# Encoder block with neighbourhood and sliding-window attention, gating and a feed-forward network

A Trainium2 kernel in Tile, and a series of changes to it. Each change is traced through the code, then its result is given.

The kernel normalises 1024 tokens into `hT`, kept as a high and a low part, and projects them to queries, keys, values and gates with three matmuls for each product. The projections are generators that yield before each matmul; `pump` advances them and counts down the entries of `later`, and `flush` runs the entries whose count has expired. `steps` weaves these projections between the four stages of attention: `part_a` forms the scores, `part_e` takes exponentials, `part_l` splits and transposes the probabilities, and `part_c` multiplies by V. Under `tc.manual_schedule` the named engines keep the order of the code, while waits between engines and the hand-over of tile slots follow from the recorded accesses. The gate and feed-forward products that follow combine seven partial products per block, and the output is normalised at the end.

## The inputs

The reference program's inputs, by name, type and shape:

~~~text
x: float32 [1, 1024, 1024]
ln0_g: float32 [1024]
ln0_b: float32 [1024]
w_in: float32 [1, 1024, 4352]
b_in: float32 [1, 4352]
na_rpb: float32 [1, 8, 15, 31]
swa_sink: float32 [1, 8]
w_branch_na: float32 [1, 512, 1024]
w_branch_swa: float32 [1, 512, 1024]
w_out: float32 [1, 1024, 1024]
b_out: float32 [1, 1024]
ln1_g: float32 [1, 1024]
ln1_b: float32 [1, 1024]
w_ff1: float32 [1, 1024, 4096]
b_ff1: float32 [1, 4096]
w_ff2: float32 [1, 4096, 1024]
b_ff2: float32 [1, 1024]
ln2_g: float32 [1, 1024]
ln2_b: float32 [1, 1024]
~~~

## The kernel

This version passes the check below. Parts that the changes do not touch are left out, as marked.

~~~python
import math
from contextlib import ExitStack
import numpy as np
import concourse.bass as bass
import concourse.tile as tile
from concourse import mybir
from concourse._compat import with_exitstack
F32 = mybir.dt.float32
F32R = mybir.dt.float32r
F16 = mybir.dt.float16
AF = mybir.ActivationFunctionType
ALU = mybir.AluOpType
P = 128
D = 1024
S = 1024
NK = D // P
GW = 64
ROWS = S // GW
NCG = 8
DFF = 4096
ALPHA = 2.0 ** 0.25
EPS = 1e-5
NEG = -1e30
C_QK = 0
C_V = 8
C_QB = 12
C_KB = 16
C_VB = 17
C_G = 18
# ... lines 30 to 34 left out
C_R = 98
C_S = 146
N_PAR = 154
B_V = 8
N_AHEAD = 4
D_W = 6, 12
D_NA = 4
D_ROPE = 4, 22, 8
D_ROPE2 = 4, 40, 4
LAG = 3
LAG2 = 1
HB = 2
D_V = 20
P_SCALE = 32768.0
V_TOP = 16384.0
V_MIN = 1e-25
C_LAG = 1
LO_ON = (2, 3, 4, 5), (1, 3, 5)
RS = 3, 3.5, 4.5, 5.5
HI_AT = -1
PREP = 5, 6, 7, 8, 8, 9, 11, 12, 13, 14, 15, 17
HI_ACT = (2, 3, 4, 5), ()
ST0=2
NO_DVE = ()
NO0=4
N_GATES = (2,), (3,), (4,), (), (5, 6, 7)
SPLIT = .25, .45
W_ON = 'v'
CNT = 48, 72
N_PRE = 188
WARM = 18, 4, 4, 2, 0, 4
TAIL = 16
TC = {}
MANUAL = {mybir.EngineType.PE, mybir.EngineType.Activation, mybir.EngineType.DVE, mybir.EngineType.Pool,
          mybir.EngineType.SP}
NQ = 4
STEPS = ((1, "a"), (2, "b"), (6, "a"), (5, "c"), (7, "a"), (3, "c"), (4, "a"))
N_HEAD = 4
PSB = dict(mm=2, s=2, t=2, o=2)
SWAP = [(i + 8) % 16 if i < 16 else i for i in range(32)]
@with_exitstack
def encoder_block(ctx, tc, x, w_in, w_br, w_out, w_ff1, w_ff2, par, rows, rpbp,
                  ident_d, masks_d, rope_d, out):
    nc = tc.nc
    PE, ACT, DVE, POOL = nc.tensor, nc.scalar, nc.vector, nc.gpsimd
    def b32(ap):
        return ap.bitcast(F32)
    cp = ctx.enter_context(tc.tile_pool(name="const", bufs=1))
    r3p = ctx.enter_context(tc.tile_pool(name="r3p", bufs=1))
    r1x, wx = ExitStack(), ExitStack()
    r1p = r1x.enter_context(tc.tile_pool(name="r1p", bufs=1))
    wp = wx.enter_context(tc.tile_pool(name="wp", bufs=3))
    pp = ctx.enter_context(tc.tile_pool(name="pp", bufs=2, space=bass.MemoryType.PSUM))
    dp = ctx.enter_context(tc.tile_pool(name="dp", bufs=1, space=bass.MemoryType.DRAM))
    pstags = ("mm", "s", "t", "o")
    def psum(tag):
        return pp.tile([P, 512], F32, tag=tag, name=f"ps_{tag}", bufs=PSB[tag])
    mhalf = cp.tile([P, 1], F32, name="mhalf")
    POOL.memset(mhalf, -0.5)
    def row_bc(i):
        return rows[i].partition_broadcast(P)
    xn1_d = dp.tile([NCG, P, D], F32, name="xn1_d")
    rr_d = dp.tile([4, D], F32, name="rr_d")
    xr0_d = dp.tile([NCG, P, D], F32, name="xr0_d")
    xr_d = dp.tile([NCG, P, D], F32, name="xr_d")
    us_d = [dp.tile([7, P, 4, 512], F32, name=f"us_d{g}") for g in range(NQ)]
    sg_d = dp.tile([8, 2, 2, P, 512], F32, name="sg_d")
    rl_d = dp.tile([8, 16, P], F32, name="rl_d")
    xv = x.rearrange("(g t) d -> g t d", g=NCG)
    ov = out.rearrange("(g t) d -> g t d", g=NCG)
    def ln_stats(z, pool, tag, rstd=True):
        st = pool.tile([P, 2, 6], F32, tag=tag + "st", name="st", bufs=2)
        mv = pool.tile([P, 4], F32, tag=tag + "mv", name="mv", bufs=3)
        for i in range(2):
            DVE.bn_stats(out=st[:, i, :], in_=z[:, i * 512:(i + 1) * 512])
        DVE.bn_aggr(out=mv[:, 0:2], in_=st)
        DVE.tensor_scalar(out=mv[:, 2:3], in0=mv[:, 1:2], scalar1=EPS, scalar2=None, op0=ALU.add)
        if rstd:
            ln_rstd(mv)
        return mv
    def ln_rstd(mv):
        POOL.tensor_tensor(out=mv[:, 3:4], in0=mv[:, 2:3], in1=mhalf, op=ALU.pow)
    n_w = [0, 2]
    def w_pair(shape=(P, 8, P)):
        i = n_w[0] % n_w[1]
        n_w[0] += 1
        return [wp.tile(list(shape), F32R, tag=f"{t}{i}", name=t, bufs=1) for t in ("whi", "wlo")]
    W_ENG = dict(v=DVE, p=POOL)[W_ON]
    def dma_w(src):
        raw = wp.tile([P, 8, P], F32, tag="raw", name="raw", bufs=2)
        nc.sync.dma_start(raw, src)
        return raw
    hT = r1p.tile([P, 2, NK, S], F32R, tag="r1", name="hT")
    ln = r3p.tile([P, 8, D], F32, tag="r3", name="ln")
    cp.tile([P, 8], F32, name="pad")
    padp = ctx.enter_context(tc.tile_pool(name="padp", bufs=1, side="right"))
    padp.tile([P, 88], F32, name="pad")
    x1p = ctx.enter_context(tc.tile_pool(name="x1p", bufs=1, side="right", reuse_waits="tile"))
    actx = ExitStack()
    ap = actx.enter_context(tc.tile_pool(name="ap", bufs=2, reuse_waits="tile"))
    def normalise(z, mv):
        POOL.tensor_scalar(out=mv[:, 2:3], in0=mv[:, 0:1], scalar1=mv[:, 3:4], scalar2=-1.0,
                           op0=ALU.mult, op1=ALU.mult)
        ACT.activation(z, z, AF.Identity, bias=mv[:, 2:3], scale=mv[:, 3:4])
    def ln0_load(half):
# ... lines 140 to 146 left out
    ident = cp.tile([P, P], F32, name="ident")
    nc.scalar.dma_start(ident, ident_d)
    prm = cp.tile([P, N_PAR], F32, name="prm")
    nc.sync.dma_start(prm, par)
    snk8 = cp.tile([P, 8], F32, name="snk8")
    def residual_rows():
        t = cp.tile([P, 4, 8], F32, name="rrow")
        for i, (x_, b_) in enumerate(((0, None), (1, 2), (3, None), (4, 5))):
            src = prm[:, C_R + 8 * x_:C_R + 8 * x_ + 8]
            POOL.tensor_scalar(out=t[:, i, :], in0=src, scalar1=ALPHA, scalar2=None, op0=ALU.mult)
            if b_ is not None:
                POOL.tensor_tensor(out=t[:, i, :], in0=t[:, i, :], in1=prm[:, C_R + 8 * b_:C_R + 8 * b_ + 8], op=ALU.add)
        nc.sync.dma_start(rr_d.rearrange("r (p j) -> p r j", j=8), t)
    r01 = x1p.tile([P, 2, D], F32, tag="m", name="r01")
    def residual0(n):
        m = n // 2
        if n % 2 == 0 and m < 4:
            z, ns = ln[:, m // 2, m % 2 * 512:(m % 2 + 1) * 512], slice(m % 2 * 512, (m % 2 + 1) * 512)
            for r, op in enumerate((ALU.mult, ALU.add)):
                DVE.tensor_tensor(out=z, in0=z, in1=r01[:, r, ns], op=op)
        elif n % 2 == 0 and m < 4 + NCG:
            nc.sync.dma_start(xr0_d[m - 4], ln[:, m - 4, :])
    ln_mv = {}
    def ln0_stats(g):
        ln_mv[g] = ln_stats(ln[:, g, :], cp, "l0", False)
# ... lines 172 to 182 left out
    zero = ap.tile([P, 512], F32R, tag="q", name="zero", bufs=3)
    DVE.memset(b32(zero), 0.0)
    idle_ps = psum("mm")
    def warm(n):
        for _ in range(n):
            PE.matmul(idle_ps, zero[:, 0:P], zero, start=True, stop=True)
    ln_ps = {}
    def ln0_bank(half, k):
        ln_ps[half, k] = psum(("t", "s", "o")[(half * NK + k) % 3])
    def ln0_t(half, k, g):
        PE.transpose(ln_ps[half, k][:, g * P:(g + 1) * P], ln[:, half * 4 + g, k * P:(k + 1) * P], ident)
    def ln0_turn(half, k):
# ... lines 195 to 197 left out
        t = ap.tile([P, 512], F32, tag=tag, name="t", bufs=dict(pl=2, pt=3).get(tag, 1))
# ... lines 199 to 206 left out
    def h_perm(part, k, half):
        return hT[:, part, k, half * 512:(half + 1) * 512]
    def nat(t, half):
        return t.rearrange("p (r g c) -> p g r c", g=NCG, c=8)[:, half * 4:half * 4 + 4]
    def grp(t):
        return t.rearrange("p (g r c) -> p g r c", r=ROWS, c=8)
    def gemm3(ps, w, act, nk=NK, k0=0, first=True, last=True):
        hi, lo = w
        for k in range(nk):
# ... lines 216 to 219 left out
    def gemm3_steps(ps, w, act):
        hi, lo = w[:2]
        for k in range(NK):
            for i, (a, b) in enumerate(((hi, 0), (hi, 1), (lo, 0))):
                yield
                PE.matmul(ps, a[:, k, :], act(b, k), start=(k == 0 and i == 0), stop=(k == NK - 1 and i == 2))
    later = []
    def defer(*fns, pe=False, early=False):
        later.append([fns[0], fns[1:], pe, early])
    def flush(pe=True, early=False):
        for e in list(later):
            if e[0] <= 0 and (pe or not e[2]) and (e[3] or not early):
                later.remove(e)
                e[1][0]()
                if e[1][1:]:
                    defer(*e[1][1:], early=e[3])
    def v_tile(store):
        both = ap.tile([P, 4096], F16, tag="vv", name="vv")
        sc = cp.tile([P, 4], F32, tag="vsc", name="vsc", bufs=3)
        vv = both[:, 2048:4096].rearrange("p (h c f) -> p h c f", h=2, c=8)
        store.append((vv, sc))
        return both, sc
    def v_split(both, sc, vf, then=None):
        a, b = both[:, 0:2048], both[:, 2048:4096]
        m = vf.rearrange("p (c t) -> p c t", c=8)
        hi, lo = (a.rearrange("p (c i t) -> p c i t", c=8, i=2)[:, :, i, :] for i in range(2))
        def scale():
            DVE.reduce_max(out=sc[:, 0:1], in_=vf, axis=mybir.AxisListType.X, apply_absolute_value=True)
            DVE.tensor_scalar(out=sc[:, 1:2], in0=sc[:, 0:1], scalar1=V_MIN, scalar2=1.0 / V_TOP,
                              op0=ALU.max, op1=ALU.mult)
            DVE.reciprocal(out=sc[:, 2:3], in_=sc[:, 1:2])
        def high():
            ACT.activation(hi, m, AF.Copy, bias=0.0, scale=sc[:, 2:3])
            if then:
                then()
        def low():
            DVE.scalar_tensor_tensor(out=lo, in0=m, scalar=sc[:, 2:3], in1=hi, op0=ALU.mult, op1=ALU.subtract)
        def turn():
            for h in range(2):
                nc.sync.dma_start_transpose(b[:, h * 1024:(h + 1) * 1024].rearrange("p (n f) -> p n f", f=64),
                                            a[h * 64:(h + 1) * 64])
        defer(4, scale, 4, high, 5, low, 8, turn)
    def proj_v(w, bias, store):
        both, sc = v_tile(store)
        vf = wp.tile([P, S], F32, tag="whi2", name="vf", bufs=1)
        for half in range(2):
            ps = psum("mm")
            yield from gemm3_steps(ps, w, lambda part, k: h_perm(part, k, half))
            def evac(ps=ps, half=half):
                ACT.activation(vf[:, half * 512:(half + 1) * 512], ps, AF.Identity, bias=bias, scale=1.0)
                if half == 1:
                    v_split(both, sc, vf)
            defer(0, evac)
    swa_sc = []
    def proj_swa_v(w, bias, store):
        both, sc = v_tile(store)
        vf = wp.tile([P, S], F32, tag="whi2", name="vf", bufs=1)
        def spread():
            t = ap.tile([P, 2], F32, tag="vs2", name="vs2", bufs=1)
            swa_sc.append(t)
            for i in range(2):
                for j in range(2):
                    ACT.copy(t[j * 64:(j + 1) * 64, i:i + 1], sc[i * 64:(i + 1) * 64, 1:2])
        for half in range(2):
            ps = psum("mm")
            yield from gemm3_steps(ps, w, lambda part, k: h_perm(part, k, half))
            def evac(ps=ps, half=half):
                ACT.activation(nat(vf, half), grp(ps), AF.Identity, bias=bias, scale=1.0)
                if half == 1:
                    v_split(both, sc, vf, spread)
            defer(0, evac)
    def cols(c0):
        return w_in[B_V + (c0 - 1024) // P]
    def cols_na(h):
        return w_in[h]
    def proj_na_qk(h, w, store):
        q = ap.tile([P, S], F32R, tag="q", name="q", bufs=3)
        kh = ap.tile([P, S], F32R, tag="kh", name="kh")
        kl = ap.tile([P, S], F32R, tag="kl", name="kl")
        store.append((q, kh, kl))
        bq, bk = prm[0:64, C_QK + h:C_QK + h + 1], prm[64:P, C_QK + h:C_QK + h + 1]
        for half in range(2):
            cs = slice(half * 512, (half + 1) * 512)
            ps = psum("mm")
            yield from gemm3_steps(ps, w, lambda part, k: h_perm(part, k, half))
            def evac(cs=cs, ps=ps):
                ACT.activation(q[0:64, cs], ps[0:64, :], AF.Identity, bias=bq, scale=1.0)
                ACT.activation(kh[64:P, cs], ps[64:P, :], AF.Identity, bias=bk, scale=1.0)
                ACT.activation(kh[0:64, cs], ps[64:P, :], AF.Identity, bias=bk, scale=1.0)
            def evac2(cs=cs, ps=ps):
# ... lines 310 to 313 left out
                DVE.tensor_copy(kl[0:64, cs], b32(kl[64:P, cs]))
            defer(0, lambda: (evac(), defer(D_NA, evac2, early=step_now[0] >= 32)), early=True)
    mk = ap.tile([P, 640], F32, tag="mk", name="mk", bufs=1)
    bd = ap.tile([P, 384], F32, tag="x1", name="bd")
    rt = ap.tile([P, 2, S], F32, tag="vv", name="rt")
    def na_bias(h):
        tb = ap.tile([P, 16, 3, 8], F32, tag="x2", name="tb", bufs=1)
        nc.sync.dma_start(tb.rearrange("p a g c -> p (a g c)"), rpbp[h])
        POOL.tensor_scalar(out=tb, in0=tb, scalar1=8.0, scalar2=None, op0=ALU.mult)
        bm = ap.tile([P, 896], F32, tag="x1", name="bm")
        for o, g0, n, m in ((0, 0, 3, mk[:, 0:384]), (384, 1, 2, mk[:, 384:640]), (640, 0, 2, mk[:, 384:640])):
# ... lines 325 to 329 left out
        def bias_of(j):
            return bm[:, 384:640] if j == 0 else bm[:, 640:896] if j == 7 else bm[:, 0:384]
# ... lines 332 to 335 left out
    def rope_step(p):
        if rope_ops:
            j = cp.tile([P, 1], F32, tag="junk", name="junk", bufs=2)
            POOL.tensor_copy(j, p)
            rope_ops.pop(0)()
            if len(rope_ops) % 5 == 1:
                rope_ops.pop(0)()
                if rope_ops:
                    defer(8, rope_ops.pop(0))
    def rope(ps, bias, half, then, late=D_ROPE):
        cs = slice(half * 512, (half + 1) * 512)
        b = []
        def evac():
            tag = ("x2", "wlo2")[n_rope[0] % 2]
            n_rope[0] += 1
            b.append((ap if tag == "x2" else wp).tile([P, 512], F32, tag=tag, name="qf", bufs=1))
            ACT.activation(b[0], ps, AF.Identity, bias=bias, scale=1.0)
        def turn():
            qf = b[0]
            qs = []
            def shuffle():
                qs.append(ap.tile([P, 512], F32, tag="vt", name="qs", bufs=1))
                DVE.stream_shuffle(qs[0], qf, SWAP)
            ops = [shuffle,
                   lambda: POOL.tensor_tensor(out=qf, in0=qf, in1=rt[:, 0, cs], op=ALU.mult),
                   lambda: POOL.tensor_tensor(out=qs[0], in0=qs[0], in1=rt[:, 1, cs], op=ALU.mult),
                   lambda: POOL.tensor_tensor(out=qf, in0=qf, in1=qs[0], op=ALU.add),
                   lambda: defer(4 if in_steps else late[1], lambda: hi(qf), late[2], lambda: lo(qf))]
            if in_steps:
                rope_ops.extend(ops)
                if len(rope_ops) == 5:
                    rope_ops.pop(0)()
            else:
                for op in ops:
                    op()
        hi, lo = then
        defer(0, evac, late[0], turn)
    def proj_swa_k(w, store):
        khs = [ap.tile([P, S], F32R, tag="kh", name="kh") for _ in range(2)]
        kls = [ap.tile([P, S], F32R, tag="kl", name="kl") for _ in range(2)]
# ... lines 376 to 391 left out
    def proj_swa_q(hp, w, store):
        qs = [ap.tile([P, S], F32R, tag="q", name="q", bufs=3) for _ in range(2)]
# ... lines 394 to 407 left out
    def band(j):
        return bd[:, 128:384] if j == 0 else bd[:, 0:256] if j == 7 else bd
    def gate_w(gi, f):
        return cols(2304 + gi * D + f * P)
    def gate_half(i, w, half):
# ... lines 413 to 415 left out
        def evac():
            s_ = wp.tile([P, 512], F32, tag="wlo2" if i == 1 else "whi2", name="sa", bufs=1)
            ACT.activation(s_, ps, AF.Identity, bias=prm[:, C_G + gi * 8 + f:C_G + gi * 8 + f + 1], scale=1.0)
            nc.sync.dma_start(sg_d[f, gi, half], s_)
        defer(0, evac)
    def gate_ahead(i):
        def both(w):
            yield from gate_half(i, w, 0)
            yield from gate_half(i, w, 1)
        return gate_w(i % 2, 8 - N_AHEAD + i // 2), both
    def blocks(todo):
        todo = list(todo)
        got = {}
        def fetch(j):
# ... lines 430 to 434 left out
            def split_lo():
                if len(got[j]) == 2:
                    got[j].append(0)
                    W_ENG.tensor_tensor(out=got[j][1], in0=raw, in1=b32(got[j][0]), op=ALU.subtract)
            def both():
                split_hi()
                split_lo()
            defer(D_W[0], split_hi, D_W[1], split_lo)
            return both
        force = {0: fetch(0)}
        yield
        for j, (_, run) in enumerate(todo):
# ... lines 447 to 449 left out
            yield from run(got[j])
    swa_kv, swa_v, swa_q, na_qk, na_v = [], [], [], [], []
    class Head:
        def __init__(self, n):
            self.n = n
            self.pairs = {}
        def get(self):
            n = self.n
            if n < 8:
                khs, kls = swa_kv[0]
                return (swa_q[n], khs[n // 4], kls[n // 4]), swa_v[0], n // 4, band, n, 4 + n // 2, (n % 2) * 64
            h = n - 8
            return na_qk[h], na_v[h // 2], h % 2, na_bias_of[h], None, h // 2, (h % 2) * 64
    na_bias_of = {}
    heads = [Head(n) for n in range(16)]
    sums_l, sums_s = {}, {}
    def part_a(s):
        hd, t = heads[s // 4], s % 4
        (q, kh, kl), _, _, bias_of, sink_h, o_chunk, o_row = hd.get()
        if t == 0 and o_row == 0:
            sums_l[o_chunk] = ap.tile([P, 2, 8], F32, tag="sl", name="sl", bufs=3)
            if sink_h is not None:
                sums_s[o_chunk] = ap.tile([P, 2, 8], F32, tag="sk", name="sk", bufs=3)
        st = ap.tile([P, 4], F32, tag="st", name="st", bufs=4)
        e = ap.tile([P, 768], F32, tag="ss", name="ss", bufs=2)
        tiles, at = [], 0
        for i in range(2):
            j = 2 * t + i
            c0, c1 = max(j - 1, 0), min(j + 2, 8)
            n = (c1 - c0) * P
            ps = psum(("s", "t")[i])
            PE.matmul(ps[:, :n], q[:, j * P:(j + 1) * P], kh[:, c0 * P:c1 * P], start=True, stop=False)
            PE.matmul(ps[:, :n], q[:, j * P:(j + 1) * P], kl[:, c0 * P:c1 * P], start=False, stop=True)
            DVE.tensor_tensor_reduce(out=e[:, at:at + n], in0=ps[:, :n], in1=bias_of(j), scale=1.0, scalar=NEG,
                                     op0=ALU.add, op1=ALU.max, accum_out=st[:, i:i + 1])
            tiles.append((at, n, c0))
            at += n
        if sink_h is None:
            DVE.tensor_scalar(out=st[:, 2:4], in0=st[:, 0:2], scalar1=-0.125, scalar2=None, op0=ALU.mult)
        else:
            DVE.tensor_scalar(out=st[:, 2:4], in0=st[:, 0:2], scalar1=snk8[:, sink_h:sink_h + 1],
                              scalar2=-0.125, op0=ALU.max, op1=ALU.mult)
        hd.pairs[t] = e, tiles, at, st
    def part_e(s):
        if s >= 64:
            return
        hd, t = heads[s // 4], s % 4
        e, tiles, n_all, st = hd.pairs[t]
        _, _, _, _, sink_h, o_chunk, o_row = hd.get()
        hh = o_row // 64
        for i, (at, n, c0) in enumerate(tiles):
            p = e[:, at:at + n]
            ACT.activation(p, p, AF.Exp, bias=st[:, 2 + i:3 + i], scale=0.125,
                           accum_out=sums_l[o_chunk][:, hh, 2 * t + i:2 * t + i + 1])
        if sink_h is not None:
            ACT.activation(sums_s[o_chunk][:, hh, 2 * t:2 * t + 2], st[:, 2:4], AF.Exp,
                           bias=prm[:, C_S + sink_h:C_S + sink_h + 1], scale=1.0)
        pl = ap.tile([P, 1536], F16, tag="pl", name="pl")
        ACT.activation(pl[:, 0:n_all], e[:, 0:n_all], AF.Copy, bias=0.0, scale=P_SCALE)
        hd.pairs[t] = e, tiles, n_all, pl
    def part_l(s):
        if s >= 64:
            return
        hd, t = heads[s // 4], s % 4
        e, tiles, n, pl = hd.pairs[t]
        DVE.scalar_tensor_tensor(out=pl[:, n:2 * n], in0=e[:, 0:n], scalar=P_SCALE, in1=pl[:, 0:n],
                                 op0=ALU.mult, op1=ALU.subtract)
        pt = ap.tile([P, 12, P], F16, tag="pt", name="pt", bufs=3)
        nc.sync.dma_start_transpose(pt[:, 0:2 * n // P, :], pl[:, 0:2 * n])
        hd.pairs[t] = tiles, n // P, pt
        rope_step(pl[:, n:n + 1])
    recip = {}
    def norm_rows(o_chunk):
        l = sums_l.pop(o_chunk)
        if o_chunk in sums_s:
            DVE.tensor_tensor(out=l, in0=l, in1=sums_s.pop(o_chunk), op=ALU.add)
        r = ap.tile([P, 16], F32, tag="rl", name="rl", bufs=2)
        DVE.reciprocal(out=r, in_=l.rearrange("p a b -> p (a b)"))
        def turn():
            ps = psum("t")
            PE.transpose(ps[0:16, 0:P], r, ident)
            rt_ = ap.tile([16, P], F32, tag="rt", name="rt", bufs=1)
            ACT.activation(rt_, ps[0:16, 0:P], AF.Copy, bias=0.0, scale=1.0 / P_SCALE)
            nc.scalar.dma_start(rl_d[o_chunk], rt_)
            if o_chunk != 3:
                defer(10, lambda: load_recip(o_chunk, ap))
        defer(14, turn, pe=True)
    def load_recip(o_chunk, pool, tag="rb", bufs=1):
        rb = recip[o_chunk] = pool.tile([P, S], F32, tag=tag, name="rb", bufs=bufs)
        for hh in range(2):
            nc.sync.dma_start(rb[hh * 64:(hh + 1) * 64, :],
                              rl_d[o_chunk, hh * 8:(hh + 1) * 8, :].rearrange("a b -> (a b)").partition_broadcast(64))
    def norm(o_chunk):
        rb = recip.pop(o_chunk)
        sc = na_v[o_chunk][1][:, 1:2] if o_chunk < 4 else swa_sc[0][:, o_chunk // 2 - 2:o_chunk // 2 - 1]
        for x in range(2):
            z = oT[:, o_chunk, x * 512:(x + 1) * 512]
            DVE.scalar_tensor_tensor(out=z, in0=z, scalar=sc, in1=rb[:, x * 512:(x + 1) * 512],
                                     op0=ALU.mult, op1=ALU.mult)
    def part_c(s):
        hd, t = heads[s // 4], s % 4
        tiles, nch, pt = hd.pairs[t]
        _, (vv, _), vi, _, _, o_chunk, o_row = hd.get()
        if t % 2 == 0:
            hd.po = psum("o")
        po = hd.po
        runs = []
        for c in range(max(2 * t - 1, 0), min(2 * t + 3, 8)):
            runs.append((c, [i for i in range(2) if abs(2 * t + i - c) <= 1]))
        runs.sort(key=lambda r: -len(r[1]))
        runs.append(runs.pop(1))
        cols_ = (t % 2) * 256
        for m, (c, ii) in enumerate(runs):
            us = [tiles[i][0] // P + c - tiles[i][2] for i in ii]
            cc = slice(cols_ + ii[0] * P, cols_ + (ii[-1] + 1) * P)
            vs = vv[:, vi, c, :]
# ... lines 566 to 573 left out
            def evac():
                ACT.copy(oo, po[64:P, :])
            def evac2():
                DVE.tensor_tensor(out=oo, in0=po[0:64, :], in1=oo, op=ALU.add)
# ... lines 578 to 586 left out
        def na_v_of(hp):
            return (cols(1024 + hp * P),
                    lambda w: proj_v(w, prm[:, C_V + hp:C_V + hp + 1], na_v))
        def na_qk_of(h):
            return cols_na(h), lambda w: proj_na_qk(h, w, na_qk)
        def swa_q_of(hp):
            return cols(1536 + hp * P), lambda w: proj_swa_q(hp, w, swa_q)
# ... lines 594 to 610 left out
    with tc.manual_schedule(engines=MANUAL):
# ... lines 612 to 625 left out
        def split_lo(i):
            DVE.tensor_tensor(out=ws[i][1], in0=raws[i], in1=b32(ws[i][0]), op=ALU.subtract)
# ... lines 628 to 630 left out
        fill = blocks(fills())
        def pump(n):
            for _ in range(n):
                if next(fill, "end") == "end":
                    for e in later:
                        e[0] = 0
                    flush()
                    return
                for e in later:
                    e[0] -= 1
# ... lines 641 to 646 left out
        for i in range(2 * NK + LAG + HB):
# ... lines 648 to 659 left out
            if i == NK:
                POOL.tensor_scalar(out=snk8, in0=prm[:, C_S:C_S + 8], scalar1=8.0, scalar2=None, op0=ALU.mult)
                residual_rows()
                for r in range(2):
# ... lines 664 to 674 left out
            for (h, w), lag in lags:
                j = i - lag - h * NK
                if 0 <= j < NK:
                    if j == 0:
                        next(gates[h][w])
                    for _ in range(3):
                        next(gates[h][w], None)
            flush()
        for e in later:
            e[0] = 0
        flush()
# ... lines 686 to 689 left out
        def steps(s, n, before_b=None, before_c=None):
            part = [int(n * SPLIT[0]), int(n * SPLIT[1])]
            part.append(n - sum(part))
            step_now[0] = s
            if 0 <= s + 1 < 64:
                part_l(s + 1)
            if s + 2 < 64:
                part_a(s + 2)
            pump(part[0])
            if before_b:
                before_b()
            flush(False, True)
            part_e(s + 2)
            if 0 <= s + 2 < 64 and (s + 2) % 8 == 7:
                norm_rows(heads[(s + 2) // 4].get()[5])
            flush(False)
            pump(part[1])
            if before_c:
                before_c()
            if s >= C_LAG:
                part_c(s - C_LAG)
            flush()
            pump(part[2])
        for n in range(0, N_PRE, 4):
            pump(4)
            flush()
            residual0(n // 4)
        oT = r3p.tile([P, 8, S], F32, tag="r3", name="oT")
        K1, K2, T1, T2 = slice(0, 4), slice(4, 8), slice(0, 512), slice(512, 1024)
        def s1_sum(i):
            DVE.tensor_tensor(out=g1, in0=b32(hT[:, 0, K1, T2]) if i == 0 else g1,
                              in1=b32(hT[:, 0, K2, T2] if i == 0 else hT[:, 1, (K1, K2)[i - 1], T2]), op=ALU.add)
# ... lines 722 to 724 left out
        def head_w0(p):
            heads_w.append(dma_w(cols(2304 + p * 256)))
        for H in range(16):
            if H >= 7 and H - 7 < 8:
                na_bias_of[H - 7] = na_bias(H - 7)
            for i in range(4):
                steps(4 * H - 2 + i, counts[H] // 4)
                if H == 15:
                    if i == 2:
                        head_w0(0)
                    if i == 0:
                        g1 = x1p.tile([P, 4, 512], F32, tag="m", name="g1")
# ... lines 737 to 740 left out
        def g_load(p):
            graw[p] = gt[:, 1].rearrange("p (c k n) -> p c k n", c=2, n=P) if p == 3 else \
                xps[p % 2].tile([P, 2, 8, P], F32, tag="m", name="graw")
        def g_fetch(p, c):
            nc.sync.dma_start(graw[p][:, c], cols(2304 + p // 2 * D + p % 2 * 256 + c * P))
        def gB(p, r, c):
            return graw[p][:, c - 1, 4 * (r - 1):4 * r, :]
        def g_sums(p, i):
            def sub(out, a, b):
                DVE.tensor_tensor(out=out, in0=a, in1=b, op=ALU.subtract)
            if i == 6:
                gT2[p] = gp.tile([P, 4, P], F32, tag="ts", name="gT2")
# ... lines 753 to 758 left out
        def g_src(p, i):
            return gT2[p] if i == 6 else gB(p, *{1: (1, 1), 2: (2, 1), 5: (1, 1), 7: (1, 2), 3: (2, 2), 4: (2, 1)}[i])
        def g_hi(p, i, src=None):
            gtags.append(gtags.pop(0))
            t = gw[p, i] = wp.tile([P, 2, 4, P], F32R, tag=gtags[-1], name="gw", bufs=1)
            ACT.copy(t[:, 0], g_src(p, i) if src is None else src)
        def g_lo(p, i, src=None):
            t = gw[p, i]
            DVE.tensor_tensor(out=t[:, 1], in0=g_src(p, i) if src is None else src, in1=b32(t[:, 0]), op=ALU.subtract)
        def g_mm(p, i):
            which = dict(STEPS)[i]
            first = i in (1, 2, 5)
            if first:
                gbank[p, which] = psum(("mm", "mm", "o", "o")[p] if which == "a" else {"b": "s", "c": "t"}[which])
            ps, w, act = gbank[p, which], gw[p, i], gop[GOP[i]]
            for k in range(4):
                for m, (a, b) in enumerate(((0, 0), (0, 1), (1, 0))):
                    PE.matmul(ps, w[:, a, k, :], act[:, b, k, :], start=(first and k == 0 and m == 0),
                              stop=(k == 3 and m == 2), skip_group_check=True)
        GOP = {1: "A11", 2: "A12", 3: "S4", 4: "A22", 5: "S1", 6: "S2", 7: "S3"}
        gop = dict(A11=hT[:, :, K1, T1], A12=hT[:, :, K2, T1], A22=hT[:, :, K2, T2], S3=hT[:, :, K1, T2])
        def g_prep(p, i, src=None):
            g_hi(p, i, src)
            g_lo(p, i, src)
        def head_prep(p, i):
            g_prep(p, i, heads_w[p][:, 4 * (i - 1):4 * i, :])
        head_w0(1)
        x = n_w[0] % 2
        gtags += ["wlo2", f"whi{x}", f"wlo{x}", f"whi{1 - x}", f"wlo{1 - x}", "whi2"]
        head_prep(0, 1)
        head_prep(0, 2)
        steps(62, TAIL)
        assert x == n_w[0] % 2
        steps(63, TAIL, lambda: g_mm(0, 1))
        head_prep(1, 1)
        steps(64, TAIL, None, lambda: g_mm(0, 2))
        pump(1000)
        head_prep(1, 2)
        actx.close()
        x0p = ctx.enter_context(tc.tile_pool(name="x0p", bufs=1, side="right", reuse_waits="tile"))
        xps = x0p, x1p
        r2x = ExitStack()
        r2p = r2x.enter_context(tc.tile_pool(name="r2p", bufs=1, side="right", reuse_waits="tile"))
        gctx = ExitStack()
        gp = gctx.enter_context(tc.tile_pool(name="gp", bufs=2, reuse_waits="tile"))
        for i, n in enumerate(("S1", "S2", "S4")):
            gop[n] = r2p.tile([P, 2, 4, 512], F32R, tag=f"r2{i}", name="g" + n)
        gt = r2p.tile([P, 2, 2048], F32, tag="r23", name="gt")
        def f_add(out, a, b, op=ALU.add):
            DVE.tensor_tensor(out=out, in0=a, in1=b, op=op)
        def part(n, i):
            return b32(gop[n][:, i])
        def form_hi(n, src):
            ACT.copy(gop[n][:, 0], src)
        def form_lo(n, src):
            f_add(gop[n][:, 1], src, part(n, 0), ALU.subtract)
        g2 = gt[:, 0].rearrange("p (a x) -> p a x", a=4)
        def g_after(p, i):
# ... lines 817 to 819 left out
            if i in take_:
                n, ps = take_[i]
                gout[p, n] = gp.tile([P, 512], F32, tag="go", name="go", bufs=4)
                ACT.copy(gout[p, n], ps)
            else:
                n, ps = add_[i]
# ... lines 826 to 830 left out
        def split_o():
# ... lines 832 to 834 left out
            oS[x] = r2p.tile([P, 2, 2, S], F32R, tag=tag, name="oS")
# ... lines 836 to 842 left out
        def o_hi(c):
            src, hi, lo = o_views(c)
            ACT.copy(hi, src)
        def o_lo(c):
            src, hi, lo = o_views(c)
            DVE.tensor_tensor(out=lo, in0=src, in1=b32(hi), op=ALU.subtract)
# ... lines 849 to 939 left out
        def b_load(f):
            braw[f] = dma_w(w_br[f])
        def b_split(f):
            i = (2, x, 1 - x)[f % 3]
            w = bws[f] = [wp.tile([P, 8, P], F32R, tag=f"{t}{i}", name=t, bufs=1) for t in ("whi", "wlo")]
# ... lines 945 to 988 left out
        mp = mctx.enter_context(tc.tile_pool(name="mp", bufs=6, reuse_waits="tile"))
        mx = r3p.tile([P, 8, S], F32, tag="r3", name="mx")
        wo = r1p.tile([P, 2, NK, D], F32R, tag="r1", name="wo")
        def o_na(part, k, half):
            return oS[k // 2][:, part, k % 2, half * 512:(half + 1) * 512]
        def o_swa(part, k, half):
            return o_na(part, 4 + k, half)
        def tok(g):
            return slice(g * P, (g + 1) * P)
        mhl = {}
        def split_mx(g):
            m = xps[g % 2].tile([P, 2, 8, P], F32R, tag="m", name="m")
# ... lines 1001 to 1004 left out
        def sg_load():
            f, gi, half = k = sgs.pop(0)
            s_ = sg[k] = mp.tile([P, 512], F32, tag="sg", name="sg")
# ... lines 1008 to 1014 left out
        def wo_load(k):
            raw = wo_raw[k] = wp.tile([P, D], F32, tag="raw", name="raw", bufs=2)
            nc.sync.dma_start(raw, w_out[k * P:(k + 1) * P, :])
        def wo_split(k):
            ACT.copy(wo[:, 0, k, :], wo_raw[k])
            DVE.tensor_tensor(out=wo[:, 1, k, :], in0=wo_raw[k], in1=b32(wo[:, 0, k, :]), op=ALU.subtract)
# ... lines 1021 to 1059 left out
    hp = ctx.enter_context(tc.tile_pool(name="hp", bufs=1, side="right", reuse_waits="tile"))
    sp = ctx.enter_context(tc.tile_pool(name="sp", bufs=1, side="right", reuse_waits="tile"))
    qx = ExitStack()
    wq = qx.enter_context(tc.tile_pool(name="wq", bufs=1, side="right", reuse_waits="tile"))
    def op_places(*ns):
        for n in ns:
            ops[n] = hp.tile([P, 2, 4, 512], F32R, tag=HT[n], name="h" + n)
    HT = dict(A11="h0", A12="h1", S1="h2", S2="h3")
    ops = {}
    op_places("A11", "A12")
    tw3 = hp.tile([P, 3, 2, 512], F32R, tag="t3", name="tw3")
    OPERAND = {1: "A11", 2: "A12", 3: "S4", 4: "A22", 5: "S1", 6: "S2", 7: "S3"}
    zs, pss = {}, {}
    def pre(g):
# ... lines 1074 to 1076 left out
        z = zs[g] = wq.tile([P, D], F32, tag="z", name="z", bufs=3)
# ... lines 1078 to 1088 left out
    def out_evac(g, n):
# ... lines 1090 to 1092 left out
        if n == 0:
            ln1_st[g] = cp.tile([P, 2, 6], F32, tag="l0st", name="st", bufs=2)
        DVE.bn_stats(out=ln1_st[g][:, n, :], in_=z[:, ns])
    def ln1_norm(g):
        mv = cp.tile([P, 4], F32, tag="l0mv", name="mv", bufs=3)
# ... lines 1098 to 1102 left out
    tps = {}
    def turn(g):
        for q in range(2):
            ps = tps[g, q] = psum("t")
            for i in range(4):
                kk = 4 * q + i
                PE.transpose(ps[:, i * P:(i + 1) * P], zs[g][:, kk * P:(kk + 1) * P], ident)
# ... lines 1110 to 1123 left out
    def combine(g):
# ... lines 1125 to 1131 left out
        s1 = wq.tile([P, 4, P], F32, tag="s1t", name="s1t", bufs=1)
        s2 = wq.tile([P, 4, P], F32, tag="s2t", name="s2t", bufs=1)
# ... lines 1134 to 1139 left out
    def w1_half(p, k):
        return w_ff1[p][:, k]
# ... lines 1142 to 1150 left out
    def take():
        ring.append(ring.pop(0))
        return ring[-1]
    def head_w(p):
        raw = wq.tile([P, 8, P], F32, tag="raw", name="raw", bufs=2)
# ... lines 1156 to 1162 left out
    A_TAGS = ("mm", "mm", "o", "o")
# ... lines 1164 to 1175 left out
    zl, rl = [hp.tile([P, 4, D], F32, tag=t, name="zl") for t in ("h3", "h2")]
    late_z = {g: (rl[:, g - 3, :] if g in (5, 6) else zl[:, min(g, 5) - 2, :]) for g in range(2, NCG)}
    def late_load(g):
        nc.sync.dma_start(late_z[g], xr0_d[g])
# ... lines 1180 to 1185 left out
    with tc.manual_schedule(engines=MANUAL):
# ... lines 1187 to 1224 left out
        def more_ring(i):
            t = xps[i].tile([P, 2, 2, 512], F32R, tag="m", name="twx")
            ring[0:0] = [t[:, 0], t[:, 1]]
        us, snaps = {}, {}
        def snap(p, name, ps):
            s = snaps[p, name] = sp.tile([P, 512], F32, tag="sn", name="sn", bufs=4)
            ACT.copy(s, ps)
        def store_u(p, i, src):
            nc.sync.dma_start(us_d[p // 4][i - 1, :, p % 4, :], src)
        waiting = []
        def settle():
            while waiting:
                waiting.pop(0)()
        def act_fn(p, i, n, ps, add, f):
            u = us[p, n] = ufree.pop(0)
# ... lines 1240 to 1271 left out
        qp = ctx.enter_context(tc.tile_pool(name="qp", bufs=1, reuse_waits="tile"))
        for i, n in enumerate(("S3", "S4", "A22")):
            ops[n] = qp.tile([P, 2, 4, 512], F32R, tag=f"q{i}", name="h" + n)
        usl = qp.tile([P, 8, 512], F32, tag="q3", name="usl")
# ... lines 1276 to 1296 left out
        pa = pa_x.enter_context(tc.tile_pool(name="pa", bufs=1, side="right", reuse_waits="tile"))
        raw1, sums = {}, {}
        def load1(p):
            raw1[p] = [pa.tile([P, 2, 4, P], F32, tag="raw", name="raw", bufs=4) for _ in range(2)]
            for k in range(2):
                nc.sync.dma_start(raw1[p][k], w1_half(p, k))
        def b1(p, r, c):
            return raw1[p][r - 1][:, c - 1]
        def sum1(p, i, a, b):
            t = sums[p, i] = pa.tile([P, 4, P], F32, tag="ts", name="ts", bufs=4)
            DVE.tensor_tensor(out=t, in0=a, in1=b, op=ALU.subtract)
# ... lines 1308 to 1320 left out
        def source1(p, i):
            return b1(p, 1, 1) if i == 1 else b1(p, 2, 1) if i == 2 else b1(p, 2, 2) if i == 3 else sums[p, i]
        def hi_lo(slot, part):
            return slot[:, part, :].rearrange("p (k c) -> p k c", k=4)
# ... lines 1325 to 1328 left out
        def lo1(p, i):
            slot = tws[p, i]
            DVE.tensor_tensor(out=hi_lo(slot, 1), in0=source1(p, i), in1=b32(hi_lo(slot, 0)), op=ALU.subtract)
# ... lines 1332 to 1339 left out
        NP = DFF // 256
# ... lines 1341 to 1356 left out
        def prep_to(n):
            while n_prep[0] < min(n, len(seq)):
                tick()
        def comb_hi(n):
            ACT.copy(ops[n][:, 0], COMB[n])
        def comb_lo(n):
            DVE.tensor_tensor(out=ops[n][:, 1], in0=COMB[n], in1=b32(ops[n][:, 0]), op=ALU.subtract)
        COMB = dict(S3=mx[:, 0:4, 512:], S4=mx[:, 4:8, 0:512], A22=mx[:, 4:8, 512:])
# ... lines 1365 to 1384 left out
        def more_tw():
            del ring[:]
            tw8 = r3p.tile([P, 8, 2, 512], F32R, tag="r3", name="tw8")
# ... lines 1388 to 1391 left out
        def rest_tile():
            rest_at[0] += 1
            return xts[1][:, rest_at[0] % 4]
        def residual_rows1():
            for r in range(2):
                nc.sync.dma_start(xts[0][:, r, :], rr_d[2 + r].partition_broadcast(P))
# ... lines 1398 to 1407 left out
        IDX = [i for i, _ in STEPS]
        LAST = [1, 2, 6, 5, 3, 7, 4]
        wring, tring, sring, gring = [], [], [], []
        raw2, tw2, sts, stg = {}, {}, {}, {}
        def turn_ring(r):
            r.append(r.pop(0))
            return r[-1]
        def load2(g, r, c):
            t = raw2[g, r, c] = turn_ring(wring)
            nc.sync.dma_start(t, w_ff2[g, r - 1, c - 1])
        def load_s(n):
            t = stg[n] = turn_ring(gring)
            nc.sync.dma_start(t, us_d[n // 7][idx(n) - 1])
        def hi2(slot, src):
            ACT.copy(slot[:, :, 0, :], src)
        def lo2(slot, src):
            DVE.tensor_tensor(out=slot[:, :, 1, :], in0=src, in1=b32(slot[:, :, 0, :]), op=ALU.subtract)
        def idx(n):
            return (IDX if n < 7 * (NQ - 1) else LAST)[n % 7]
        def hi_s(n):
            sts[n] = turn_ring(sring)
            hi2(sts[n], stg[n])
        def lo_s(n):
            lo2(sts[n], stg[n])
# ... lines 1432 to 1435 left out
        def sums2(n):
            g, i = n // 7, idx(n)
            B = lambda r, c: raw2[g, r, c]
            def sub(out, a, b):
                DVE.tensor_tensor(out=out, in0=a, in1=b, op=ALU.subtract)
# ... lines 1441 to 1449 left out
        def hi_t(n):
            tw2[n] = turn_ring(tring)
            hi2(tw2[n], source2(n))
# ... lines 1453 to 1458 left out
        def slot2(tag):
            return hp.tile([P, 4, 2, 512], F32R, tag=tag, name="t2") if tag[0] == "h" else \
                qp.tile([P, 4, 2, 512], F32R, tag=tag, name="t2")
        def turn_over(i):
            if i == 1:
                t = hp.tile([P, 2, 4, 512], F32, tag="h0", name="w2a")
# ... lines 1465 to 1468 left out
            elif i == 6:
# ... lines 1470 to 1472 left out
                pb = ctx.enter_context(tc.tile_pool(name="pb", bufs=1, side="right", reuse_waits="tile"))
                t = pb.tile([P, 3, 4, 512], F32, tag="w2", name="w2b")
# ... lines 1475 to 1494 left out
        LOOK = 9
        n_res = 0
        for n, (p, i) in enumerate(seq):
# ... lines 1498 to 1504 left out
            if n == 12:
                xts.append(x1p.tile([P, 2, D], F32, tag="m", name="rr"))
                xts.append(x0p.tile([P, 4, 512], F32, tag="m", name="rst"))
                residual_rows1()
            ff1_mm(p, i)
            if (p, i) == (NP - 1, 6):
                t = hp.tile([P, 2, 4, 512], F32, tag="h3", name="stg")
# ... lines 1512 to 1526 left out
        acc = r3p.tile([P, NCG, D], F32, tag="r3", name="acc")
# ... lines 1528 to 1539 left out
        ADD = {1: ("a", 0, 0), 2: ("b", 0, 0), 6: ("a", 0, 1), 5: ("c", 4, 1), 7: ("a", 4, 1), 3: ("c", 0, 1),
# ... lines 1541 to 1555 left out
        def finals():
            return (cp.tile([P, 2, 6], F32, tag="fst", name="st", bufs=8),
                    cp.tile([P, 8], F32, tag="fmv", name="mv", bufs=8))
        def t1_sum(g, h):
            if h == 0:
                fin[g] = finals()
            junk = sp.tile([P, 512], F32, tag="sn", name="junk", bufs=4)
# ... lines 1563 to 1579 left out
        def squares(g):
            mv = fin[g][1]
            for h in range(2):
                junk = sp.tile([P, 512], F32, tag="sn", name="junk", bufs=4)
                ACT.activation(junk, acc[:, g, halves[h]], AF.Square, bias=mv[:, 0:1], scale=1.0,
                               accum_out=mv[:, 6 + h:7 + h])
        def rstd(g):
# ... lines 1587 to 1589 left out
            POOL.tensor_tensor(out=mv[:, 3:4], in0=mv[:, 1:2], in1=mhalf, op=ALU.pow)
        def both(g):
            st, mv = fin[g]
            DVE.bn_aggr(out=mv[:, 4:6], in_=st)
# ... lines 1594 to 1610 left out
        def scale(g, hs=(0, 1)):
            for h in hs:
                ACT.activation(ys[g, h], ys[g, h], AF.Copy, bias=0.0, scale=fin[g][1][:, 3:4])
# ... lines 1614 to 1622 left out
        def quarter_scale():
            y = ys[6, 1][:, 0:256]
            ACT.activation(y, y, AF.Copy, bias=0.0, scale=fin[6][1][:, 3:4])
# ... lines 1626 to 1633 left out
        NB = 7 * NQ
        L3, L7, L4 = NB - 3, NB - 2, NB - 1
        for n in range(L3):
            i = idx(n)
            lastg = n >= NB - 7
            for j in range(4):
# ... lines 1640 to 1662 left out
                if n == 1 and j == 1:
                    t = qp.tile([P, 2, 4, 512], F32, tag="q3", name="w2c")
# ... lines 1665 to 1683 left out
        t = hp.tile([P, 2, 4, 512], F32, tag="h3", name="ty")
# ... lines 1685 to 1726 left out
def kernel(**inputs):
# ... lines 1728 to 1732 left out
    par = np.concatenate([
# ... lines 1734 to 1746 left out
        np.tile(a["swa_sink"].reshape(1, 8), (128, 1)),
# ... lines 1748 to 1768 left out
    args = [nc.dram_tensor(n, v.shape, mybir.dt.from_np(v.dtype), kind="ExternalInput").ap()
            for n, v in arrays.items()]
    o = nc.dram_tensor("out_0", (S, D), F32, kind="ExternalOutput").ap()
# ... lines 1772 to 1777 left out
~~~

## The check

Each version is built for the chip and then run in the instruction-level simulator with its race detector on. The run must end, and the outputs must be finite and agree with the reference within bounds. A version can fail by a data race (a PSUM bank conflict among them), a semaphore race, a deadlock, NaN or inf, wrong values, a read of memory that it has not written, or a refusal by the build. The simulator fills memory that was never written with NaN and refuses most reads of bytes that still belong to an earlier tile. Tile gives a tile its slot at its first write; tiles of one tag take their slots in the order in which the code first writes them, while other ready work may be reordered; a deadlock over slots is found when the kernel is built.

## Change 1, to the kernel above

This one passes the check and is taken as given; some later changes start from it.

~~~diff
--- before.py
+++ after.py
@@ -258,10 +258,10 @@
             for h in range(2):
                 nc.sync.dma_start_transpose(b[:, h * 1024:(h + 1) * 1024].rearrange("p (n f) -> p n f", f=64),
                                             a[h * 64:(h + 1) * 64])
-        defer(4, scale, 4, high, 5, low, 8, turn)
+        defer(4, scale, 4, high, 5, low, 3, turn)
     def proj_v(w, bias, store):
         both, sc = v_tile(store)
-        vf = wp.tile([P, S], F32, tag="whi2", name="vf", bufs=1)
+        vf = both[:, 2048:4096].bitcast(F32)
         for half in range(2):
             ps = psum("mm")
             yield from gemm3_steps(ps, w, lambda part, k: h_perm(part, k, half))
~~~

## Change 2, on top of change 1

~~~diff
--- before.py
+++ after.py
@@ -239,8 +239,9 @@
         vv = both[:, 2048:4096].rearrange("p (h c f) -> p h c f", h=2, c=8)
         store.append((vv, sc))
         return both, sc
-    def v_split(both, sc, vf, then=None):
+    def v_split(both, sc, then=None):
         a, b = both[:, 0:2048], both[:, 2048:4096]
+        vf = b.bitcast(F32)
         m = vf.rearrange("p (c t) -> p c t", c=8)
         hi, lo = (a.rearrange("p (c i t) -> p c i t", c=8, i=2)[:, :, i, :] for i in range(2))
         def scale():
@@ -268,12 +269,12 @@
             def evac(ps=ps, half=half):
                 ACT.activation(vf[:, half * 512:(half + 1) * 512], ps, AF.Identity, bias=bias, scale=1.0)
                 if half == 1:
-                    v_split(both, sc, vf)
+                    v_split(both, sc)
             defer(0, evac)
     swa_sc = []
     def proj_swa_v(w, bias, store):
         both, sc = v_tile(store)
-        vf = wp.tile([P, S], F32, tag="whi2", name="vf", bufs=1)
+        vf = both[:, 2048:4096].bitcast(F32)
         def spread():
             t = ap.tile([P, 2], F32, tag="vs2", name="vs2", bufs=1)
             swa_sc.append(t)
@@ -286,7 +287,7 @@
             def evac(ps=ps, half=half):
                 ACT.activation(nat(vf, half), grp(ps), AF.Identity, bias=bias, scale=1.0)
                 if half == 1:
-                    v_split(both, sc, vf, spread)
+                    v_split(both, sc, spread)
             defer(0, evac)
     def cols(c0):
         return w_in[B_V + (c0 - 1024) // P]
@@ -523,17 +524,19 @@
         l = sums_l.pop(o_chunk)
         if o_chunk in sums_s:
             DVE.tensor_tensor(out=l, in0=l, in1=sums_s.pop(o_chunk), op=ALU.add)
+        sc = (na_v[o_chunk] if o_chunk < 4 else swa_v[0])[1]
+        DVE.tensor_scalar(out=l, in0=l, scalar1=P_SCALE, scalar2=sc[:, 2:3], op0=ALU.mult, op1=ALU.mult)
         r = ap.tile([P, 16], F32, tag="rl", name="rl", bufs=2)
         DVE.reciprocal(out=r, in_=l.rearrange("p a b -> p (a b)"))
         def turn():
             ps = psum("t")
             PE.transpose(ps[0:16, 0:P], r, ident)
             rt_ = ap.tile([16, P], F32, tag="rt", name="rt", bufs=1)
-            ACT.activation(rt_, ps[0:16, 0:P], AF.Copy, bias=0.0, scale=1.0 / P_SCALE)
-            nc.scalar.dma_start(rl_d[o_chunk], rt_)
+            ACT.copy(rt_, ps[0:16, 0:P])
+            nc.sync.dma_start(rl_d[o_chunk], rt_)
             if o_chunk != 3:
-                defer(10, lambda: load_recip(o_chunk, ap))
-        defer(14, turn, pe=True)
+                load_recip(o_chunk, ap)
+        defer(6, turn, pe=True)
     def load_recip(o_chunk, pool, tag="rb", bufs=1):
         rb = recip[o_chunk] = pool.tile([P, S], F32, tag=tag, name="rb", bufs=bufs)
         for hh in range(2):
~~~

The change places `proj_swa_v`'s `vf` in `both`, folds `P_SCALE` and `sc[:, 2:3]` into `l` in `norm_rows`, and runs `turn` and `load_recip` sooner. Two things are to be checked: whether `load_recip` reads `rl_d` only after the store of `rt_` has landed, and whether `sc` has the same partition axis as `l` and enters the result exactly once, given `norm`.

`rl_d` is a tile of the DRAM pool `dp`. `turn` issues `nc.sync.dma_start(rl_d[o_chunk], rt_)` and then, for every chunk but 3, `load_recip(o_chunk, ap)`, whose loads read those rows on the same queue. The Trainium skill's page on DMA says that a shared queue gives no order and the completion semaphore does. The store is recorded first and `rl_d` is tracked, so the loads wait for it to land.

In `l`, partition p is query p of a 128-token block, and the 16 columns are head and block. `sc` comes from `reduce_max` over `vf`, whose partitions are V channels; `sc[:, 1:2]` is a channel's maximum over 16384 and `sc[:, 2:3]` its reciprocal. The new `tensor_scalar` multiplies query p's sum by channel p's factor, so `r` becomes `sc[:, 1:2]` / (l * P_SCALE).

`P_SCALE` still enters once. `norm`, unchanged, multiplies `oT` by the channel's `sc[:, 1:2]`, which alone undoes the scaling in `high`. V's scale therefore enters twice, once on the wrong axis. A maximum of 1 gives an extra factor of 1/16384, so attention almost vanishes from the output.

Verdict: it gives wrong values.

Result: the version gave wrong values.

~~~text
output 0 (1, 1024, 1024): relative error 4.874e-01 (under 2e-2 is asked for); farthest at (0, 92, 639): -2.8158857822418213 for -0.3286682069301605
~~~

## Change 3, on top of change 1

This one passes the check and is taken as given; a later change starts from it.

~~~diff
--- before.py
+++ after.py
@@ -239,8 +239,9 @@
         vv = both[:, 2048:4096].rearrange("p (h c f) -> p h c f", h=2, c=8)
         store.append((vv, sc))
         return both, sc
-    def v_split(both, sc, vf, then=None):
+    def v_split(both, sc, then=None):
         a, b = both[:, 0:2048], both[:, 2048:4096]
+        vf = b.bitcast(F32)
         m = vf.rearrange("p (c t) -> p c t", c=8)
         hi, lo = (a.rearrange("p (c i t) -> p c i t", c=8, i=2)[:, :, i, :] for i in range(2))
         def scale():
@@ -268,12 +269,12 @@
             def evac(ps=ps, half=half):
                 ACT.activation(vf[:, half * 512:(half + 1) * 512], ps, AF.Identity, bias=bias, scale=1.0)
                 if half == 1:
-                    v_split(both, sc, vf)
+                    v_split(both, sc)
             defer(0, evac)
     swa_sc = []
     def proj_swa_v(w, bias, store):
         both, sc = v_tile(store)
-        vf = wp.tile([P, S], F32, tag="whi2", name="vf", bufs=1)
+        vf = both[:, 2048:4096].bitcast(F32)
         def spread():
             t = ap.tile([P, 2], F32, tag="vs2", name="vs2", bufs=1)
             swa_sc.append(t)
@@ -286,7 +287,7 @@
             def evac(ps=ps, half=half):
                 ACT.activation(nat(vf, half), grp(ps), AF.Identity, bias=bias, scale=1.0)
                 if half == 1:
-                    v_split(both, sc, vf, spread)
+                    v_split(both, sc, spread)
             defer(0, evac)
     def cols(c0):
         return w_in[B_V + (c0 - 1024) // P]
~~~

## Change 4, to the kernel above

This one passes the check and is taken as given; a later change starts from it.

~~~diff
--- before.py
+++ after.py
@@ -37,7 +37,7 @@
 N_PAR = 154
 B_V = 8
 N_AHEAD = 4
-D_W = 6, 12
+D_W = 20, 6
 D_NA = 4
 D_ROPE = 4, 22, 8
 D_ROPE2 = 4, 40, 4
@@ -128,7 +128,7 @@
     ln = r3p.tile([P, 8, D], F32, tag="r3", name="ln")
     cp.tile([P, 8], F32, name="pad")
     padp = ctx.enter_context(tc.tile_pool(name="padp", bufs=1, side="right"))
-    padp.tile([P, 88], F32, name="pad")
+    padp.tile([P, 120], F32, name="pad")
     x1p = ctx.enter_context(tc.tile_pool(name="x1p", bufs=1, side="right", reuse_waits="tile"))
     actx = ExitStack()
     ap = actx.enter_context(tc.tile_pool(name="ap", bufs=2, reuse_waits="tile"))
@@ -235,7 +235,7 @@
                     defer(*e[1][1:], early=e[3])
     def v_tile(store):
         both = ap.tile([P, 4096], F16, tag="vv", name="vv")
-        sc = cp.tile([P, 4], F32, tag="vsc", name="vsc", bufs=3)
+        sc = cp.tile([P, 4], F32, tag="l0mv", name="mv", bufs=3)
         vv = both[:, 2048:4096].rearrange("p (h c f) -> p h c f", h=2, c=8)
         store.append((vv, sc))
         return both, sc
@@ -468,9 +468,9 @@
         (q, kh, kl), _, _, bias_of, sink_h, o_chunk, o_row = hd.get()
         if t == 0 and o_row == 0:
             sums_l[o_chunk] = ap.tile([P, 2, 8], F32, tag="sl", name="sl", bufs=3)
-            if sink_h is not None:
-                sums_s[o_chunk] = ap.tile([P, 2, 8], F32, tag="sk", name="sk", bufs=3)
-        st = ap.tile([P, 4], F32, tag="st", name="st", bufs=4)
+            sums_s[o_chunk] = ap.tile([P, 2, 8], F32, tag="sk", name="sk", bufs=3)
+        st = ap.tile([P, 2], F32, tag="st", name="st", bufs=4)
+        nm = sums_s[o_chunk][:, o_row // 64, 2 * t:2 * t + 2]
         e = ap.tile([P, 768], F32, tag="ss", name="ss", bufs=2)
         tiles, at = [], 0
         for i in range(2):
@@ -485,25 +485,24 @@
             tiles.append((at, n, c0))
             at += n
         if sink_h is None:
-            DVE.tensor_scalar(out=st[:, 2:4], in0=st[:, 0:2], scalar1=-0.125, scalar2=None, op0=ALU.mult)
+            DVE.tensor_scalar(out=nm, in0=st, scalar1=-0.125, scalar2=None, op0=ALU.mult)
         else:
-            DVE.tensor_scalar(out=st[:, 2:4], in0=st[:, 0:2], scalar1=snk8[:, sink_h:sink_h + 1],
+            DVE.tensor_scalar(out=nm, in0=st, scalar1=snk8[:, sink_h:sink_h + 1],
                               scalar2=-0.125, op0=ALU.max, op1=ALU.mult)
-        hd.pairs[t] = e, tiles, at, st
+        hd.pairs[t] = e, tiles, at, nm
+        if s > 0:
+            rope_step(nm[:, 0:1])
     def part_e(s):
         if s >= 64:
             return
         hd, t = heads[s // 4], s % 4
-        e, tiles, n_all, st = hd.pairs[t]
+        e, tiles, n_all, nm = hd.pairs[t]
         _, _, _, _, sink_h, o_chunk, o_row = hd.get()
         hh = o_row // 64
         for i, (at, n, c0) in enumerate(tiles):
             p = e[:, at:at + n]
-            ACT.activation(p, p, AF.Exp, bias=st[:, 2 + i:3 + i], scale=0.125,
+            ACT.activation(p, p, AF.Exp, bias=nm[:, i:i + 1], scale=0.125,
                            accum_out=sums_l[o_chunk][:, hh, 2 * t + i:2 * t + i + 1])
-        if sink_h is not None:
-            ACT.activation(sums_s[o_chunk][:, hh, 2 * t:2 * t + 2], st[:, 2:4], AF.Exp,
-                           bias=prm[:, C_S + sink_h:C_S + sink_h + 1], scale=1.0)
         pl = ap.tile([P, 1536], F16, tag="pl", name="pl")
         ACT.activation(pl[:, 0:n_all], e[:, 0:n_all], AF.Copy, bias=0.0, scale=P_SCALE)
         hd.pairs[t] = e, tiles, n_all, pl
@@ -517,12 +516,17 @@
         pt = ap.tile([P, 12, P], F16, tag="pt", name="pt", bufs=3)
         nc.sync.dma_start_transpose(pt[:, 0:2 * n // P, :], pl[:, 0:2 * n])
         hd.pairs[t] = tiles, n // P, pt
-        rope_step(pl[:, n:n + 1])
     recip = {}
     def norm_rows(o_chunk):
-        l = sums_l.pop(o_chunk)
-        if o_chunk in sums_s:
-            DVE.tensor_tensor(out=l, in0=l, in1=sums_s.pop(o_chunk), op=ALU.add)
+        l, sk = sums_l.pop(o_chunk), sums_s.pop(o_chunk)
+        if o_chunk >= 4:
+            for hh in range(2):
+                n = C_S + 2 * (o_chunk - 4) + hh
+                ACT.activation(sk[:, hh], sk[:, hh], AF.Exp, bias=prm[:, n:n + 1], scale=1.0)
+        defer(8, lambda: norm_recip(o_chunk, l, sk))
+    def norm_recip(o_chunk, l, sk):
+        if o_chunk >= 4:
+            DVE.tensor_tensor(out=l, in0=l, in1=sk, op=ALU.add)
         r = ap.tile([P, 16], F32, tag="rl", name="rl", bufs=2)
         DVE.reciprocal(out=r, in_=l.rearrange("p a b -> p (a b)"))
         def turn():
@@ -533,7 +537,7 @@
             nc.scalar.dma_start(rl_d[o_chunk], rt_)
             if o_chunk != 3:
                 defer(10, lambda: load_recip(o_chunk, ap))
-        defer(14, turn, pe=True)
+        defer(10, turn, pe=True)
     def load_recip(o_chunk, pool, tag="rb", bufs=1):
         rb = recip[o_chunk] = pool.tile([P, S], F32, tag=tag, name="rb", bufs=bufs)
         for hh in range(2):
@@ -691,14 +695,14 @@
             part = [int(n * SPLIT[0]), int(n * SPLIT[1])]
             part.append(n - sum(part))
             step_now[0] = s
-            if 0 <= s + 1 < 64:
-                part_l(s + 1)
             if s + 2 < 64:
                 part_a(s + 2)
             pump(part[0])
             if before_b:
                 before_b()
             flush(False, True)
+            if 0 <= s + 1 < 64:
+                part_l(s + 1)
             part_e(s + 2)
             if 0 <= s + 2 < 64 and (s + 2) % 8 == 7:
                 norm_rows(heads[(s + 2) // 4].get()[5])
@@ -793,6 +797,8 @@
         head_prep(1, 1)
         steps(64, TAIL, None, lambda: g_mm(0, 2))
         pump(1000)
+        while later:
+            pump(1)
         head_prep(1, 2)
         actx.close()
         x0p = ctx.enter_context(tc.tile_pool(name="x0p", bufs=1, side="right", reuse_waits="tile"))
~~~

## Change 5, on top of change 3

~~~diff
--- before.py
+++ after.py
@@ -274,7 +274,7 @@
     swa_sc = []
     def proj_swa_v(w, bias, store):
         both, sc = v_tile(store)
-        vf = both[:, 2048:4096].bitcast(F32)
+        vf = wp.tile([P, S], F32, tag="whi2", name="vf", bufs=1)
         def spread():
             t = ap.tile([P, 2], F32, tag="vs2", name="vs2", bufs=1)
             swa_sc.append(t)
~~~

The change makes `proj_swa_v` evacuate into a `whi2` tile `vf` again, while `v_split` keeps taking its `vf` from `b`. Two things are to be checked: whether the `whi2` slot is free when `evac` first writes it, and whether the bytes that `scale`, `high` and `low` read through `b` are those that `proj_swa_v`'s `evac` wrote.

Tag `whi2` of `wp` has one slot. With `n_w = [0, 2]`, `w_pair` hands out `whi0` and `whi1`, so weight pairs do not compete for it. A gate's `sa` tile can hold it, but its only reader, `nc.sync.dma_start(sg_d[f, gi, half], s_)`, is issued in the same `evac` that writes it. The kernel above passes with this same tile in this tag, so the slot is granted.

`evac` now writes `nat(vf, half)`, 512 columns a half, into that `whi2` tile. It then calls `v_split(both, sc, spread)`, which is not given the tile: inside, `vf = b.bitcast(F32)` with `b = both[:, 2048:4096]`. The first deferred function is `scale`, whose `DVE.reduce_max` reads all 1024 F32 words of `b`.

The writers of the SWA `both` are `high` and `low`, which write `a`, and `turn`, which writes `b` at the end of the chain. When `reduce_max` runs, nothing has written this tile's second half, so the `vv` tile is read uninitialised. A chip would be harmed too: the projected V stays unread in `whi2`, and leftover bytes are scaled and split in its place.

Verdict: it reads memory that it has not written, or goes out of bounds.

Result: the version read memory that it had not written, or went out of bounds.

~~~text
RuntimeError: Attempt to read data for sbuf tensor vv_591 (id: 73) accessed memory that's uninitialized
~~~

## Change 6, on top of change 4

~~~diff
--- before.py
+++ after.py
@@ -537,7 +537,7 @@
             nc.scalar.dma_start(rl_d[o_chunk], rt_)
             if o_chunk != 3:
                 defer(10, lambda: load_recip(o_chunk, ap))
-        defer(10, turn, pe=True)
+        defer(14, turn, pe=True)
     def load_recip(o_chunk, pool, tag="rb", bufs=1):
         rb = recip[o_chunk] = pool.tile([P, S], F32, tag=tag, name="rb", bufs=bufs)
         for hh in range(2):
~~~

The change lengthens the delay before `turn` in `norm_recip` from 10 to 14, after the 8 that `norm_rows` already defers. Two things are to be checked: whether `load_recip` has filled `recip[o_chunk]` before each `norm` call pops it, and whether the last chunk's `turn` runs, and writes `rl_d`, before `actx.close()` and the later load of that chunk.

`load_recip` is deferred by `turn`, and `turn` carries `pe=True`, so `flush(False)` skips it; it runs in the full `flush()` after `part_c`. With `counts`, whose lines are left out, taken to hold `CNT`'s 48 and 72, a step has 12 or 18 pumps, split 3, 5, 4 or 4, 8, 6. At 12, `norm_recip` runs in the next step's `flush(False)`; full flushes follow 5 and 17 pumps later. At 18 it runs in its own step's `flush()`, and the next is 18 pumps on. Passing from 12 to 18 gives 8 and 26; from 18 to 12 gives 14. A count of 10 and a count of 14 expire before the same `flush()` each time, so `load_recip` fills `recip[o_chunk]` at an unmoved point ahead of `norm`'s `recip.pop(o_chunk)`.

The last chunk's `norm_rows` is in `steps(61)`, and the steps behind it have `TAIL` = 16, split 4, 7, 5. The full flushes then come within these steps, so `turn` runs by `steps(63)`. `while later: pump(1)` also empties the list before `actx.close()`. The store into `rl_d[3]` is therefore recorded ahead of the close and of the later load, which waits on the tracked `rl_d`.

Verdict: it passes the check.

Result: the version passed the check.

## Change 7, to the kernel above

~~~diff
--- before.py
+++ after.py
@@ -273,7 +273,7 @@
     swa_sc = []
     def proj_swa_v(w, bias, store):
         both, sc = v_tile(store)
-        vf = wp.tile([P, S], F32, tag="whi2", name="vf", bufs=1)
+        vf = both[:, 2048:4096].bitcast(F32)
         def spread():
             t = ap.tile([P, 2], F32, tag="vs2", name="vs2", bufs=1)
             swa_sc.append(t)
~~~

The change places `proj_swa_v`'s `vf` in the second half of its `both` tile, leaving `proj_v` on `whi2` and the delays in `v_split` alone. Two things are to be checked: whether `turn`'s transposes into `b` come after `low`'s last read of `vf`, and whether the `vv` slot can be granted at the first `evac`, in order with `rt` and the other `both` tiles.

`both[:, 2048:4096]` is 2048 F16, 4096 bytes, which is exactly the 1024 F32 of `vf`, and the same bytes as `b`. `evac` fills them in two halves of 512 columns and then passes `vf` to `v_split`. `scale` reads `vf` and writes `sc`; `high` reads `vf` and `sc[:, 2:3]` and writes `hi`; `low` reads `vf` and `hi` and writes `lo`. `turn` is deferred only after `low` has run, and its transposes read `a`, which holds `hi` and `lo`. That tracked read waits for `low` to complete, so no read of `vf` is left when `b` is written.

Tag `vv` has two slots, shared by `rt` and the `both` tiles. `rope` needs `rt` for eight SWA heads whose queries pass through three `q` slots, so `rt` is still held after head 0. Heads 0 to 7 read `swa_v[0]`; an NA tile ahead of it would be held for heads 8 and 9, behind those readers, and the passing kernel rules that order out. The SWA tile is thus, with `rt`, one of the first two of the tag. Writing it at the first `evac` instead of at `high` waits for no release.

Verdict: it passes the check.

Result: the version passed the check.
